# A change to a kernel

A Trainium2 kernel in Tile. Each change is traced through the code before it is run; then its result is given, and at the end why.

## The inputs

From the reference program:

~~~python
D_MODEL = 2048
BATCH = 1
SEQ = 256
DEPTH = 2
N_MIXERS = 2
N_FOX = (DEPTH + 1) // 2
N_SWA = DEPTH // 2
Q_BLOCK = 128
FOX_HEADS = 16
FOX_HEAD_DIM = D_MODEL // FOX_HEADS
FOX_WIDTH = FOX_HEADS * FOX_HEAD_DIM
SWA_HEAD_DIM = 64
SWA_Q_HEADS = D_MODEL // SWA_HEAD_DIM
SWA_KV_HEADS = SWA_Q_HEADS // 8
SWA_GROUP = SWA_Q_HEADS // SWA_KV_HEADS
SWA_WINDOW = 128
ROPE_THETA = 500000.0
ROPE_DIM = SWA_HEAD_DIM // 4
D_FF = 5632
CONV_WIDTH = 3
DEEPNORM_ALPHA = (2.0 * DEPTH) ** 0.25
DEEPNORM_BETA = (8.0 * DEPTH) ** -0.25
LN_EPS = 1e-5
ADA_SCALE = 0.2
MAX_POS_OFFSET = 4096
kernel_name = "hybrid_fox_swa_sink_convffn_deepnorm_adaln"
_drawn_inputs = setup_inputs
def setup_inputs(seed: int = 0) -> dict:
    key = jax.random.key(seed)
    ks = jax.random.split(key, 20)
    f32 = jnp.float32
    n = lambda k, shape, s: (jax.random.normal(k, shape, f32) * s)
    D = D_MODEL
    x = n(ks[0], (BATCH, SEQ, D), 1.0)
    c = n(ks[1], (BATCH, D), 1.0)
    offset = jax.random.randint(ks[2], (BATCH, 1), 0, MAX_POS_OFFSET, dtype=jnp.int32)
    positions = (offset + jnp.arange(SEQ, dtype=jnp.int32)[None, :]).astype(jnp.int32)
    fox_w_in = n(ks[3], (N_FOX, D, 3 * FOX_WIDTH + FOX_HEADS), D ** -0.5)
    fox_b_f = n(ks[4], (N_FOX, FOX_HEADS), 0.1)
    fox_w_o = n(ks[5], (N_FOX, FOX_WIDTH, D), FOX_WIDTH ** -0.5 * DEEPNORM_BETA)
    swa_w_in = n(ks[6], (N_SWA, D, (SWA_Q_HEADS + 2 * SWA_KV_HEADS) * SWA_HEAD_DIM), D ** -0.5)
    swa_sinks = n(ks[7], (N_SWA, SWA_Q_HEADS), 0.5)
    swa_w_o = n(ks[8], (N_SWA, SWA_Q_HEADS * SWA_HEAD_DIM, D), (SWA_Q_HEADS * SWA_HEAD_DIM) ** -0.5 * DEEPNORM_BETA)
    ada_w = n(ks[9], (DEPTH, D, 6 * D), ADA_SCALE * D ** -0.5)
    ada_b = n(ks[10], (DEPTH, 6 * D), 0.02)
    ffn_w_up = n(ks[11], (DEPTH, D, 2 * D_FF), D ** -0.5)
    ffn_conv_w = n(ks[12], (DEPTH, CONV_WIDTH, 2 * D_FF), CONV_WIDTH ** -0.5)
    ffn_conv_b = n(ks[13], (DEPTH, 2 * D_FF), 0.02)
    ffn_w_down = n(ks[14], (DEPTH, D_FF, D), D_FF ** -0.5 * DEEPNORM_BETA)
    ln_mix_g = 1.0 + n(ks[15], (DEPTH, D), 0.02)
    ln_mix_b = n(ks[16], (DEPTH, D), 0.02)
    ln_ffn_g = 1.0 + n(ks[17], (DEPTH, D), 0.02)
    ln_ffn_b = n(ks[18], (DEPTH, D), 0.02)
    return {"x": x, "c": c, "positions": positions,
            "fox_w_in": fox_w_in, "fox_b_f": fox_b_f, "fox_w_o": fox_w_o,
            "swa_w_in": swa_w_in, "swa_sinks": swa_sinks, "swa_w_o": swa_w_o,
            "ada_w": ada_w, "ada_b": ada_b,
            "ffn_w_up": ffn_w_up, "ffn_conv_w": ffn_conv_w, "ffn_conv_b": ffn_conv_b, "ffn_w_down": ffn_w_down,
            "ln_mix_g": ln_mix_g, "ln_mix_b": ln_mix_b, "ln_ffn_g": ln_ffn_g, "ln_ffn_b": ln_ffn_b}
def setup_inputs(seed=0):
    import zlib
    import numpy as np
    out = dict(_drawn_inputs(seed))
    spreads = {}
    factors = {'fox_b_f': 6.275, 'swa_sinks': 8.0, 'ada_b': 2.834, 'ffn_conv_b': 6.378}
    for name, (base, spread) in spreads.items():
        noise = np.random.default_rng([zlib.crc32(name.encode()), seed]).standard_normal(out[name].shape)
        drawn = base * np.exp(spread * noise) if base else spread * noise
        out[name] = __import__('jax').numpy.asarray(drawn.astype(out[name].dtype))
    for name, factor in factors.items():
        out[name] = (out[name] * factor).astype(out[name].dtype)
    return out
~~~

## The kernel

This version passes the check below. Parts that the changes do not touch are left out, as marked.

~~~python
import math
from contextlib import ExitStack
import numpy as np
import concourse.bass as bass
import concourse.tile as tile
from concourse import mybir
from concourse._compat import with_exitstack
F32 = mybir.dt.float32
F32R = mybir.dt.float32r
I32 = mybir.dt.int32
AF = mybir.ActivationFunctionType
ALU = mybir.AluOpType
AX = mybir.AxisListType
P = 128
D = 2048
S = 256
NT = S // P
KC = D // P
DEPTH = 2
FH = 16
FW = 2048
SQ = 32
SKV = 4
SG = SQ // SKV
DH2 = 64
DFF = 5632
CW = 3
ALPHA = (2.0 * DEPTH) ** 0.25
EPS = 1e-5
ROPE_DIM = 16
ROPE_THETA = 500000.0
NEG = -1.0e30
WB = 512
UK = 4
@with_exitstack
def hybrid_trunk(ctx: ExitStack, tc: tile.TileContext, a: dict, out: bass.AP):
    nc = tc.nc
    if []:
        ctx.enter_context(tc.manual_schedule(engines={getattr(mybir.EngineType, e) for e in []}))
    f32 = lambda t: t.bitcast(F32)
    cst = ctx.enter_context(tc.tile_pool(name="cst", bufs=1))
    wp = ctx.enter_context(tc.tile_pool(name="wp", bufs=10))
    hl = ctx.enter_context(tc.tile_pool(name="hl", bufs=4))
    gp = ctx.enter_context(tc.tile_pool(name="gp", bufs=24))
    tp = ctx.enter_context(tc.tile_pool(name="tp", bufs=4))
    sp = ctx.enter_context(tc.tile_pool(name="sp", bufs=4))
    psp = ctx.enter_context(tc.tile_pool(name="psp", bufs=8, space=bass.MemoryType.PSUM))
    def wtile(name="w"):
        return wp.tile([P, 2, WB], F32, tag="w", name=name)
    def gtile(name="g"):
        return gp.tile([P, 2, S], F32R, tag="g", name=name)
    def ttile(name="t"):
        return tp.tile([P, 2 * S], F32, tag="t", name=name)
    def bank(name="sm"):
        return psp.tile([P, 512], F32, tag="ps", name=name)
    def w_banks():
        return [bank("ws").rearrange("p (a s) -> p a s", a=2) for _ in range(2)]
    def x_banks():
        return [bank("xs") for _ in range(NT)]
    def mm(o, lhsT, rhs, start=False, stop=False, **kw):
        return nc.tensor.matmul(o, lhsT, rhs, start=start, stop=stop, **kw)
    def pin(ins, on=True):
        if on:
            tc.keep_in_program_order(ins)
    def split(h, l, src):
        nc.scalar.copy(h, src)
        nc.vector.tensor_tensor(l, src, f32(h), op=ALU.subtract)
    def split_v(h, l, src):
        nc.vector.tensor_copy(h, src)
        nc.vector.tensor_tensor(l, src, f32(h), op=ALU.subtract)
    rows0 = ttile("rows0").rearrange("p (a b) -> p a b", b=P)
    NADA = 6 * KC
# ... lines 73 to 75 left out
    ident = cst.tile([P, P], F32, name="ident")
# ... lines 77 to 79 left out
    ones = cst.tile([P, P], F32, name="ones")
    nc.gpsimd.memset(ones, 1.0)
    mask = cst.tile([P, 3, P], F32, name="mask")
# ... lines 83 to 87 left out
    sel = cst.tile([P, 2, FH], F32, name="sel")
# ... lines 89 to 93 left out
    x = cst.tile([P, NT, D], F32, name="x")
    csil = cst.tile([KC, P], F32, name="csil")
    nc.scalar.activation(csil, rows0[:KC, 0, :], AF.Silu)
    cact = cst.tile([P, KC], F32, name="cact")
# ... lines 98 to 100 left out
    acol = cst.tile([P, DEPTH, NADA], F32, name="acol")
# ... lines 102 to 104 left out
    NF = 2 * DFF // P
    HR = ROPE_DIM // 2
    lcol = cst.tile([P, 4, DEPTH, KC], F32, name="lcol")
    ccol = cst.tile([P, DEPTH, CW + 1, NF], F32, name="ccol")
    sink = cst.tile([P, SQ], F32, name="sink")
    nsink = cst.tile([P, SQ], F32, name="nsink")
    sint = cst.tile([P, NT, HR], F32, name="sint")
    cost = cst.tile([P, NT, HR], F32, name="cost")
    def columns():
        r = ttile("rows").rearrange("p (a b) -> p a b", b=P)
        for l in range(1, DEPTH):
            nc.gpsimd.dma_start(r[:NADA, l, :], adab[l])
        for q, nm in enumerate(("ln_mix_g", "ln_mix_b", "ln_ffn_g", "ln_ffn_b")):
            nc.gpsimd.dma_start(r[q * 32:(q + 1) * 32, 0, :], a[nm].rearrange("l (r p) -> (l r) p", p=P))
        yield
        for l in range(1, DEPTH):
            pt = bank()
            nc.tensor.transpose(pt[:, :NADA], r[:NADA, l, :], ident[:NADA, :NADA])
            yield
            nc.vector.tensor_copy(acol[:, l, :], pt[:, :NADA])
        pt = bank()
        nc.tensor.transpose(pt[:, :P], r[:, 0, :], ident)
        yield
        nc.vector.tensor_copy(lcol.rearrange("p a b c -> p (a b c)"), pt[:, :P])
        for l in range(DEPTH):
            r = ttile("rows").rearrange("p (a b) -> p a b", b=P)
            for j in range(CW):
                nc.gpsimd.dma_start(r[:NF, j, :], a["ffn_conv_w"][l, j].rearrange("(r p) -> r p", p=P))
            nc.gpsimd.dma_start(r[:NF, CW, :], a["ffn_conv_b"][l].rearrange("(r p) -> r p", p=P))
            yield
            pt = bank()
            for j in range(CW + 1):
                nc.tensor.transpose(pt[:, j * NF:(j + 1) * NF], r[:NF, j, :], ident[:NF, :NF])
            yield
            nc.vector.tensor_copy(ccol[:, l].rearrange("p a b -> p (a b)"), pt[:, :(CW + 1) * NF])
    def rotary():
        nc.gpsimd.dma_start(sink, a["swa_sinks"][0].partition_broadcast(P))
        posr = cst.tile([NT, P], I32, name="posr")
        nc.gpsimd.dma_start(posr, a["positions"].rearrange("b (t p) -> (b t) p", p=P))
        yield
        nc.vector.tensor_scalar_mul(nsink, sink, -1.0)
        posf = cst.tile([NT, P], F32, name="posf")
        nc.vector.tensor_copy(posf, posr)
        yield
        pt = bank()
        nc.tensor.transpose(pt[:, :NT], posf, ident[:NT, :NT])
        yield
        posc = cst.tile([P, NT], F32, name="posc")
        nc.vector.tensor_copy(posc, pt[:, :NT])
        inv = [float(np.float32(ROPE_THETA ** (-2.0 * i / ROPE_DIM))) for i in range(HR)]
        ang = cst.tile([P, NT, HR], F32, name="ang")
        for i in range(HR):
            nc.vector.tensor_scalar_mul(ang[:, :, i], posc, inv[i])
        nturn = cst.tile([P, NT, HR], F32, name="nturn")
        nint = cst.tile([P, NT, HR], I32, name="nint")
        nc.vector.tensor_scalar_mul(nturn, ang, 1.0 / (2.0 * math.pi))
        nc.vector.tensor_copy(nint, nturn)
        nc.vector.tensor_copy(nturn, nint)
        c1 = 6.28125
        c2 = float(np.float32(np.floor((2 * math.pi - c1) * 2 ** 21) / 2 ** 21))
        c3 = 2 * math.pi - c1 - c2
        for cc in (c1, c2, c3):
            nc.vector.scalar_tensor_tensor(ang, nturn, -cc, ang, op0=ALU.mult, op1=ALU.add)
        PI = float(np.nextafter(np.float32(math.pi), np.float32(0)))
        nc.vector.tensor_scalar(ang, ang, PI, -PI, op0=ALU.min, op1=ALU.max)
        nc.vector.scalar_tensor_tensor(nturn, ang, -1.0, ang, op0=ALU.mult, op1=ALU.max)
        nc.vector.tensor_scalar(nturn, nturn, -1.0, 0.5 * math.pi, op0=ALU.mult, op1=ALU.add)
        yield
        nc.scalar.activation(sint, ang, AF.Sin)
        nc.scalar.activation(cost, nturn, AF.Sin)
    feeds, post, work = [], [], []
    def then(fn):
        work.append(fn)
        if len(work) == 1 and not ahead[0]:
            settle()
    ahead = [0]
    def settle(left=0):
        while work and (ahead[0] > left or not left):
            f = work.pop(0)
            rest(f, *work)
            f()
    def rest(*items):
        n = 0
        for f in items:
            if f in residuals:
                residuals[f]()
                n += 1
            elif f in weights:
                n += 1
            if n > 2 - (items[0] not in weights):
                return
    residuals, weights = {}, set()
    def defer(gen):
        post.append(gen)
    def run_post():
        for g in list(post):
            if next(g, post) is post:
                post.remove(g)
    def flush():
        while post:
            run_post()
    def stream(wsrc, row0, col, ks, use):
        for kc in ks[::2]:
            r0 = (row0 + kc) * P
            w = wtile()
            pin(nc.sync.dma_start(w, wsrc[r0:r0 + 2 * P, col:col + WB].rearrange("(k p) f -> p k f", p=P)), False)
            h = hl.tile([P, 2, WB], F32R, tag="wh", name="wh")
            l = hl.tile([P, 2, WB], F32R, tag="wl", name="wl")
            pin(nc.scalar.copy(h, w), False)
            def go(kc=kc, h=h, l=l):
                ahead[0] -= 1
                run_post()
                use(kc, h, l)
                if feeds:
                    feeds.pop(0)()
                tick()
            def residual_(w=w, h=h, l=l, go=go):
                pin(nc.vector.tensor_tensor(l, w, f32(h), op=ALU.subtract), False)
                del residuals[go]
            ahead[0] += 1
            weights.add(go)
            residuals[go] = residual_
            work.append(go)
            settle(2)
    def x_mm(ps, kc, h, l, stat, last, first=0, ts=range(NT)):
        for t in ts:
            for i in range(2):
                xh, xl = stat(kc + i, t)
                mm(ps[t], xh, h[:, i, :], start=kc + i == first)
                mm(ps[t], xh, l[:, i, :])
                mm(ps[t], xl, h[:, i, :], stop=kc + i == last)
    def x_mm_end(ps, stat, nk, n):
        kept = []
        def use(kc, h, l):
            end = kc >= nk - 2 * n
            x_mm(ps, kc, h, l, stat, nk - 1, ts=(0,) if end else range(NT))
            if end:
                kept.append((kc, h, l))
            if kc + 2 >= nk:
                for e in kept:
                    x_mm(ps, *e, stat, nk - 1, ts=(1,))
        return use
    def w_mm(ps, kc, h, l, last=KC - 1, first=0):
        for i in range(2):
            for f in range(4):
                o = ps[f // 2][:, f % 2, :]
                wh, wl = h[:, i, f * P:(f + 1) * P], l[:, i, f * P:(f + 1) * P]
                mm(o, wh, hH[:, kc + i, :], start=kc + i == first and f % 2 == 0, skip_group_check=True)
                mm(o, wh, hL[:, kc + i, :], skip_group_check=True)
                mm(o, wl, hH[:, kc + i, :], stop=kc + i == last, skip_group_check=True)
    def x_stationary(wsrc, col, k0, nk, stat, end=0):
        ps = x_banks()
        use = x_mm_end(ps, stat, nk, end) if end else lambda kc, h, l: x_mm(ps, kc, h, l, stat, nk - 1)
        stream(wsrc, k0, col, list(range(nk)), use)
        return ps
    def w_stationary(wsrc, col):
        ps = w_banks()
        stream(wsrc, 0, col, list(range(KC)), lambda kc, h, l: w_mm(ps, kc, h, l))
        return ps
    bg = {"wait": [], "run": [], "n": 0, "at": 0, "gap": 1}
    def later(gens, lag=1):
        bg["wait"].extend((g, lag) for g in gens)
    def step():
        bg["n"] += 1
        for e in list(bg["run"]):
            e[1] += 1
            if e[1] % e[2] == 0 and next(e[0], bg) is bg:
                bg["run"].remove(e)
        if bg["wait"] and bg["n"] >= bg["at"]:
            g, lag = bg["wait"].pop(0)
            bg["at"] = bg["n"] + bg["gap"]
            if next(g, bg) is not bg:
                bg["run"].append([g, 0, lag])
    def drain():
        while bg["wait"] or bg["run"]:
            step()
    def tick():
        ada_tick()
        if not feeds:
            step()
# ... lines 285 to 288 left out
    held = []
    HELD = {(0,4):False,(1,4):False}
    def ada_vector(l, v):
        row = v % 3 == 2
        if (l, v) in HELD and HELD[l, v]:
            q = [cst.tile([P, 512], F32, tag=f"ha{i}", name="ha") for i in range(4)]
            part = lambda c, n: q[c // 512][:, c % 512:c % 512 + n]
            step_ = 512
        else:
            acc = cst.tile([P, D], F32, tag="acc", name="acc")
# ... lines 299 to 315 left out
        if row:
# ... lines 317 to 319 left out
            g = cst.tile([P, D], F32, tag="gate", name="gate")
# ... lines 321 to 327 left out
        ps = []
        def sums():
            ps.append(bank())
            for k in range(KC):
                pin(mm(ps[0][:, k:k + 1], part(k * P, P), ones[:, 0:1], start=True, stop=True))
        def finish():
            cv = cst.tile([P, KC], F32, tag=f"cv{v}", name="cv")
            pin(nc.vector.scalar_tensor_tensor(cv, ps[0][:, :KC], 1.0 if v % 3 else 0.0,
                                               acol[:, l, v * KC:(v + 1) * KC], op0=ALU.add, op1=ALU.add), True)
            cols[l, v] = cv
# ... lines 338 to 346 left out
    def release():
        for s_, _ in held:
            s_()
        for _, f_ in held:
            f_()
        held.clear()
        ada["held"] = False
    def ada_step():
        if ada["gen"] is None:
            if not ada_list or ada.get("held"):
                return
            ada["gen"] = ada_vector(*ada_list.pop(0))
        if next(ada["gen"], ada) is ada:
            ada["gen"] = None
    def ada_tick():
        ada["debt"] += ada["rate"]
        while ada["debt"] >= 1.0:
            ada["debt"] -= 1.0
            ada_step()
    def ada_need(l, v):
        while (l, v) not in cols and (l, v) not in gates and (l, v) not in ready_cols:
            ada_step()
    hH = cst.tile([P, KC, S], F32R, name="hH")
    hL = cst.tile([P, KC, S], F32R, name="hL")
    cst.tile([P, 24], F32, name="gap")
    def mod_turn(k, n=1):
        ps = [bank() for _ in range(n)]
        os = []
        for j in range(2):
            o = ps[j % n][:, j // n * S:(j // n + 1) * S]
            for t in range(NT):
                nc.tensor.transpose(o[:, t * P:(t + 1) * P], x[:, t, (k + j) * P:(k + j + 1) * P], ident)
            os.append(o)
        return os
    def mod_pair(G, B, k, ps, fast=False):
        tmp = ttile()
        if fast:
            for j in range(2):
                o = tmp[:, j * S:(j + 1) * S]
                g, b = G[:, k + j:k + j + 1], B[:, k + j:k + j + 1]
                nc.scalar.activation(hH[:, k + j, :], ps[j], AF.Identity, bias=b, scale=g)
                nc.vector.tensor_scalar(o, ps[j], g, b, op0=ALU.mult, op1=ALU.add)
                nc.vector.tensor_tensor(hL[:, k + j, :], o, f32(hH[:, k + j, :]), op=ALU.subtract)
            return
        nc.scalar.activation(tmp[:, :S], ps[0], AF.Identity, bias=B[:, k:k + 1], scale=G[:, k:k + 1])
        nc.vector.tensor_scalar(tmp[:, S:], ps[1], G[:, k + 1:k + 2], B[:, k + 1:k + 2],
                                op0=ALU.mult, op1=ALU.add)
        split(hH[:, k:k + 2, :], hL[:, k:k + 2, :], tmp.rearrange("p (j s) -> p j s", j=2))
    def hstat(kc, t):
        return hH[:, kc, t * P:(t + 1) * P], hL[:, kc, t * P:(t + 1) * P]
    def modulate(G, B, norm):
        def feed(k):
            if k % 4 == 0:
                norm(k // 4)
            mod_pair(G, B, k, mod_turn(k, 2), k < 4)
        feeds.extend([lambda k=k: feed(k) for k in range(0, KC, 2)])
        for _ in range(2):
            feeds.pop(0)()
    def opening(plan, proj):
        CB = 2 * P
        QK = 1024 // CB
        for v in range(2):
            cols[0, v] = cst.tile([P, KC], F32, tag=f"cv{v}", name="cv")
        def sums(cb, v, acc, ps):
            for kq in range(0, KC, QK):
                w = wp.tile([P, QK, CB], F32, tag="w", name="wo")
                nc.sync.dma_start(w, a["ada_w"][0, kq * P:(kq + QK) * P, v * D + cb * CB:v * D + (cb + 1) * CB]
                                  .rearrange("(k p) f -> p k f", p=P))
                for k in range(QK):
                    kc = kq + k
                    if kc % 8 >= 8 - 1:
                        for j in range(2):
                            c = 2 * v + j
                            mm(ps[:, c:c + 1], w[:, k, j * P:(j + 1) * P], cact[:, kc:kc + 1],
                               start=c == 0 and kc == 8 - 1, skip_group_check=True)
                    elif kc < 2:
                        nc.vector.tensor_scalar_mul(acc[:, v, k % 2, :], w[:, k, :], cact[:, kc:kc + 1])
                    else:
                        nc.vector.scalar_tensor_tensor(acc[:, v, k % 2, :], w[:, k, :], cact[:, kc:kc + 1],
                                                       acc[:, v, k % 2, :], op0=ALU.mult, op1=ALU.add)
                yield
        accs = cst.tile([P, D], F32, tag="acc", name="oacc").rearrange("p (c v q f) -> p c v q f", c=2, v=2, q=2)
        for cb, items in enumerate(plan):
            k = 2 * cb
            todo = [(*it, part) for it in items for part in range(3)]
            n = len(todo)
            if cb == D // CB:
                for it in todo:
                    proj(*it)
                break
            acc = accs[:, cb % 2]
            ps = bank("cps")
            steps = [g for v in range(2) for g in [sums(cb, v, acc, ps)] * (KC // QK)]
            for i, g in enumerate(steps):
                if i == 0 and cb % 2 == 0:
                    c = slice(cb * CB, (cb + 2) * CB)
                    nc.sync.dma_start(x[:, :, c], a["x"][0][:, c].rearrange("(t p) d -> p t d", p=P))
                next(g)
                while todo and n - len(todo) < (i + 1) * n // len(steps):
                    proj(*todo.pop(0))
            for c in range(4):
                for q in range(2):
                    mm(ps[:, c:c + 1], acc[:, c // 2, q, c % 2 * P:(c % 2 + 1) * P], ones[:, 0:1],
                       stop=q == 1, skip_group_check=True)
            tps = mod_turn(k)
            for v in range(2):
                nc.vector.scalar_tensor_tensor(cols[0, v][:, k:k + 2], ps[:, 2 * v:2 * v + 2], float(v),
                                               acol[:, 0, v * KC + k:v * KC + k + 2], op0=ALU.add, op1=ALU.add)
            mod_pair(cols[0, 1], cols[0, 0], k, tps)
    stats = cst.tile([P, NT, D // 512, nc.vector.BN_STATS_DIM], F32, name="stats")
    mhalf = cst.tile([P, 1], F32, name="mhalf")
    nc.gpsimd.memset(mhalf, -0.5)
    moments = [None] * NT
    def residual(ps, d, gate, last):
        for t in range(NT):
            tmp = ttile()
            nc.vector.tensor_tensor(tmp, ps[t], gate[:, d * 512:(d + 1) * 512], op=ALU.mult)
            xs = x[:, t, d * 512:(d + 1) * 512]
            nc.vector.tensor_tensor(xs, xs, tmp, op=ALU.add)
            if last:
                nc.vector.bn_stats(stats[:, t, d, :], xs)
                if d == D // 512 - 1:
                    mv = sp.tile([P, 2], F32, tag="mv", name="mv")
                    nc.vector.bn_aggr(mv, stats[:, t].rearrange("p a b -> p (a b)"))
                    rs = sp.tile([P, 2], F32, tag="rs", name="rs")
# ... lines 472 to 478 left out
    def normalise(d):
        for t in range(NT):
            mu, rs, nm = moments[t]
            xs = x[:, t, d * 512:(d + 1) * 512]
            if t == 0:
                nc.scalar.activation(xs, xs, AF.Identity, scale=rs, bias=nm)
            else:
                nc.vector.tensor_scalar(xs, xs, mu, rs, op0=ALU.subtract, op1=ALU.mult)
    def ln_rows(name, l):
        gb, bb = [], []
        for c in range(0, D, D // 2):
            for b, nm in ((gb, "_g"), (bb, "_b")):
                w = wtile("ln")
                nc.sync.dma_start(w.rearrange("p a f -> p (a f)"), a[name + nm][l, c:c + D // 2].partition_broadcast(P))
                b += [w[:, 0, :], w[:, 1, :]]
        return gb, bb
    def affine(name, l):
        gb, bb = ln_rows(name, l)
        yield
        for d in range(D // 512):
            c = slice(d * 512, (d + 1) * 512)
            for t in range(NT):
                pin(nc.vector.scalar_tensor_tensor(x[:, t, c], x[:, t, c], ALPHA, gb[d], op0=ALU.mult, op1=ALU.mult))
                pin(nc.vector.scalar_tensor_tensor(x[:, t, c], bb[d], ALPHA, x[:, t, c], op0=ALU.mult, op1=ALU.add))
                yield
    def scaled():
        for d in range(D // 512):
            nc.scalar.mul(x[:, :, d * 512:(d + 1) * 512], x[:, :, d * 512:(d + 1) * 512], ALPHA)
            yield
    def merged(l, v, lng, lnb, ll):
        sh, sc = cols[l, v], cols[l, v + 1]
        G = sp.tile([P, KC], F32, tag="G", name="G")
        B = sp.tile([P, KC], F32, tag="B", name="B")
        nc.vector.tensor_tensor(G, sc, lcol[:, lng, ll, :], op=ALU.mult)
        nc.vector.tensor_tensor(B, sc, lcol[:, lnb, ll, :], op=ALU.mult)
        nc.vector.tensor_tensor(B, B, sh, op=ALU.add)
        return G, B
    def probs(S_ps, skc=None, nskc=None):
        regs = ((0, P), (P, 3 * P))
        nm = sp.tile([P, 2], F32, tag="nm", name="nm")
        pr = f32(gtile("pr")).rearrange("p a b -> p (a b)")[:, :3 * P]
        ss = sp.tile([P, 2], F32, tag="ss", name="ss")
# ... lines 521 to 528 left out
        if skc is not None:
            es = sp.tile([P, 2], F32, tag="es", name="es")
# ... lines 531 to 536 left out
    def attend(scores, o_halves, rr, v, sinks=()):
        sps = bank("S")
        scores(sps)
        yield
        pr = probs(sps, *sinks)
        yield
        tps = bank("T")
        for b in range(3):
            nc.tensor.transpose(tps[:, b * P:(b + 1) * P], pr[:, b * P:(b + 1) * P], ident)
        pT = f32(gtile("pT")).rearrange("p a b -> p (a b)")[:, :3 * P]
        nc.scalar.copy(pT, tps[:, :3 * P])
        yield
        ops = bank("o")
        for b, (d0, s0, s1) in enumerate(((0, 0, 2 * P), (P, 2 * P, 3 * P))):
            mm(ops[:, d0:S], v(b), pT[:, s0:s1], start=b == 0, stop=b == 1, skip_group_check=True)
        oh, ol = o_halves()
        split(oh, ol, ops[rr, :S])
    def o_tile(kc):
        if kc >= KC - 4:
            return hH[:, kc, :], hL[:, kc, :]
        g = gtile("oT")
        return g[:, 0, :], g[:, 1, :]
    def out_proj(oT, full, w_o, l):
        def stat(kc, t):
            while kc not in full:
                step()
            return oT[kc][0][:, t * P:(t + 1) * P], oT[kc][1][:, t * P:(t + 1) * P]
        ps = {d: x_banks() for d in range(2)}
        def part(d, ks):
            use = x_mm_end(ps[d], stat, KC, 2) if d == D // WB - 1 else                 lambda kc, h, l_: x_mm(ps[d], kc, h, l_, stat, KC - 1)
            stream(w_o, 0, d * WB, ks, use)
        for i, ks in enumerate((range(0, 8), range(8, 12))):
            then(lambda i=i: ada.update(rate=((1.4,1.4,1.8,1.8), (0.9,)*4)[l][i]))
            for d in range(2):
                part(d, list(ks))
        then(lambda: ada_need(l, 2))
        for d in range(D // WB):
            if d < 2:
                part(d, list(range(12, KC)))
            else:
                then(lambda d=d: ada.update(rate=((1.4,1.4,1.8,1.8), (0.9,)*4)[l][d]))
                ps[d] = x_banks()
                part(d, list(range(KC)))
            then(lambda d=d: defer(residual(ps[d], d, gates[l, 2], True)))
        then(lambda: (flush(), ada.update(gate_free=True)))
    def fox(l, j):
        w_in, w_o = a["fox_w_in"][j], a["fox_w_o"][j]
        scale = float(P) ** -0.5
        A0, Bm = cst.tile([P, S], F32, name="A0"), gtile("Bm")[:, 0, :]
        bfc = cst.tile([P, 1], F32, name="bfc")
        nc.gpsimd.memset(bfc, 0.0)
        for b in range(4):
            nc.sync.dma_start(bfc[32 * b:32 * b + FH, :], a["fox_b_f"][j:j + 1].rearrange("l h -> h l"))
        wf = wp.tile([P, KC, FH], F32, tag="w", name="wf")
        nc.sync.dma_start(wf, w_in[:, 3 * FW:3 * FW + FH].rearrange("(k p) f -> p k f", p=P))
        fh, fl = ([gtile(n).rearrange("p a b -> p (a b)").rearrange("p (k f) -> p k f", f=P) for _ in range(4)]
                  for n in ("fh", "fl"))
        for q in range(4):
            nc.gpsimd.memset(f32(fh[q]), 0.0)
            nc.gpsimd.memset(f32(fl[q]), 0.0)
            src = wf[:, q * 4:(q + 1) * 4, :]
            for b in range(4):
                bs = slice(32 * b, 32 * b + FH)
                split_v(fh[q][:, :, bs], fl[q][:, :, bs], src)
        def forget():
            lg = bank("lg")
            for kc in range(KC):
                wh, wl = fh[kc // 4][:, kc % 4, :], fl[kc // 4][:, kc % 4, :]
                mm(lg[:, :S], wh, hH[:, kc, :], start=kc == 0)
                mm(lg[:, :S], wh, hL[:, kc, :])
                mm(lg[:, :S], wl, hH[:, kc, :], stop=kc == KC - 1)
            yield
            ze, cc = ttile("ze"), ttile("cc")
            z, e, cum = ze[:, :S], ze[:, S:], cc[:, :S]
            nc.vector.tensor_scalar_add(z, lg[:, :S], bfc)
            nc.vector.scalar_tensor_tensor(e, z, -1.0, z, op0=ALU.mult, op1=ALU.max)
            nc.scalar.activation(e, e, AF.Exp, scale=-1.0)
            nc.scalar.activation(e, e, AF.Ln, bias=1.0)
            yield
            nc.vector.scalar_tensor_tensor(z, z, 0.0, e, op0=ALU.min, op1=ALU.subtract)
            nc.gpsimd.memset(e, 1.0)
            nc.vector.tensor_tensor_scan(cum, e, z, 0.0, op0=ALU.mult, op1=ALU.add)
            cH = gtile("cH")[:, 0, :]
            nc.vector.tensor_copy(cH, cum)
            nc.vector.tensor_tensor(z, cum, f32(cH), op=ALU.subtract)
            nc.gpsimd.memset(A0, 0.0)
            nc.gpsimd.memset(f32(Bm), 1.0)
            nc.vector.tensor_copy(A0[64:64 + FH, :], f32(cH)[64:64 + FH, :])
            nc.vector.tensor_copy(A0[96:96 + FH, :], z[96:96 + FH, :])
            nc.vector.tensor_scalar_mul(Bm[0:FH, :], f32(cH)[0:FH, :], -1.0)
            nc.vector.tensor_scalar_mul(Bm[32:32 + FH, :], z[32:32 + FH, :], -1.0)
            ready.append(True)
        ready = []
        oT, full = {}, set()
        def evac_v(ps, V, then, old):
            for t in range(NT):
                v = f32(gtile("v")).rearrange("p a b -> p (a b)")
                if old:
                    nc.vector.tensor_tensor(v, ps[t], old[t], op=ALU.add)
                else:
                    nc.scalar.copy(v, ps[t])
                V.append(v)
                yield
            later(then, 2)
        def evac_qk(ps, part, qk, old):
            for b in range(2):
                src = ps[b]
                if old:
                    src = ttile("sum").rearrange("p (a s) -> p a s", a=2)
                    nc.vector.tensor_tensor(src, ps[b], old[b].rearrange("p (a s) -> p a s", a=2), op=ALU.add)
                th, tl = gtile("qh"), gtile("ql")
                if part == 0:
                    nc.scalar.mul(th, src, scale)
                    nc.vector.scalar_tensor_tensor(tl, src, scale, f32(th), op0=ALU.mult, op1=ALU.subtract)
                else:
                    split(th, tl, src)
                qk.append((th, tl))
                yield
        def head(blk, hh, q, k, V):
            h = blk * 4 + hh
            assert ready
            qh, ql = (i[:, hh % 2, :] for i in q[hh // 2])
            kh, kl = (i[:, hh % 2, :] for i in k[hh // 2])
            A = gtile("A")[:, 0, :]
            if True:
                nc.scalar.activation(A, A0, AF.Identity, scale=sel[:, 0, h:h + 1], bias=sel[:, 1, h:h + 1])
            else:
                nc.vector.tensor_scalar(A, A0, sel[:, 0, h:h + 1], sel[:, 1, h:h + 1],
                                        op0=ALU.mult, op1=ALU.add)
            yield
            def scores(sps):
                for r in range(2):
                    o = sps[:, r * P:(r + 1) * P + r * P]
                    qs = slice(r * P, (r + 1) * P)
                    ks = slice(0, (r + 1) * P)
                    mm(o, A[:, qs], Bm[:, ks], start=True, skip_group_check=True)
                    mm(o, qh[:, qs], kh[:, ks], skip_group_check=True)
                    mm(o, qh[:, qs], kl[:, ks], skip_group_check=True)
                    mm(o, ql[:, qs], kh[:, ks], stop=True, skip_group_check=True)
            def o_halves():
                oT[h] = o_tile(h)
                full.add(h)
                return oT[h]
            hs = slice(hh * P, (hh + 1) * P)
            yield from attend(scores, o_halves, slice(0, P), lambda b: V[b][:, hs])
        TC = KC // 2
        plan = [[], [(0, 0)], [(0, 1)], [(0, 2)], [(0, 3), (1, 0)], [(1, 1), (1, 2)], [(1, 3), (1, 4)], [(1, 5), (1, 6)], [(1, 7)]]
        done, banks, old = {}, {}, {}
        last = {}
        for items in plan:
            for blk, k2 in items:
                last[blk] = 2 * k2 + 1
        def first_block(blk, k2, part):
            if part == 0 and blk not in banks:
                def change():
                    for b, ps in banks.items():
                        if b not in old:
                            old[b] = []
                            for i, p in enumerate(ps):
                                g = [f32(gtile("part")).rearrange("p a b -> p (a b)") for _ in range(2)]
                                for gi, pi in zip(g, p):
                                    nc.scalar.copy(gi, pi if i == 2 else pi.rearrange("p a s -> p (a s)"))
                                old[b].append(g)
                    banks[blk] = w_banks(), w_banks(), x_banks()
                then(change)
            k = 2 * k2
            def use(kc, h, l):
                if part < 2:
                    w_mm(banks[blk][part], kc, h, l, last[blk])
                else:
                    x_mm(banks[blk][part], kc, h, l, hstat, last[blk])
            stream(w_in, 0, part * FW + blk * WB, [k, k + 1], use)
            done[blk] = k + 2
        opening(plan, first_block)
        settle()
        later([forget(), columns(), rotary(), scaled()])
        for blk, rate in zip((1,0,2,3), (.9,1.1,1.2,1.4)):
            then(lambda rate=rate: ada.update(rate=rate))
            q, k, V = [], [], []
            n = done.get(blk, 0)
            def more(part, banks_, mul):
                if n == KC:
                    return banks[blk][part]
                ps = banks_()
                stream(w_in, 0, part * FW + blk * WB, list(range(n, KC)), lambda kc, h, l: mul(ps, kc, h, l, n))
                return ps
            o = old.get(blk, [None] * 3)
            wm = lambda ps, kc, h, l, n: w_mm(ps, kc, h, l, first=n)
            pq = more(0, w_banks, wm)
            then(lambda ps=pq, q=q, o=o: defer(evac_qk(ps, 0, q, o[0])))
            pk = more(1, w_banks, wm)
            then(lambda ps=pk, k=k, o=o: defer(evac_qk(ps, 1, k, o[1])))
            pv = more(2, x_banks, lambda ps, kc, h, l, n: x_mm(ps, kc, h, l, hstat, KC - 1, first=n))
            then(lambda ps=pv, V=V, o=o, hs=[head(blk, hh, q, k, V) for hh in range(4)]: defer(evac_v(ps, V, hs, o[2])))
        out_proj(oT, full, w_o, l)
    def rope(t, buf, nh):
        t1, t2, t3 = (tp.tile([P, SG, HR], F32, tag=n, bufs=1, name=n)[:, :nh, :] for n in ("r1", "r2", "r3"))
        a1, a2 = buf[:, :, 0:HR], buf[:, :, HR:2 * HR]
        cs = cost[:, t:t + 1, :].broadcast_to([P, nh, HR])
        sn = sint[:, t:t + 1, :].broadcast_to([P, nh, HR])
        nc.vector.tensor_tensor(t1, a1, sn, op=ALU.mult)
        nc.vector.tensor_tensor(t2, a2, sn, op=ALU.mult)
        nc.vector.tensor_tensor(t3, a1, cs, op=ALU.mult)
        nc.vector.tensor_tensor(a2, a2, cs, op=ALU.mult)
        nc.vector.tensor_tensor(a1, t3, t2, op=ALU.subtract)
        nc.vector.tensor_tensor(a2, a2, t1, op=ALU.add)
    def swa(l, j):
        w_in, w_o = a["swa_w_in"][j], a["swa_w_o"][j]
        KOFF = SQ * DH2
        kT = [[gtile("kT") for _ in range(SKV // 2)] for _ in range(2)]
        Vg = wtile("V")
        V = [Vg[:, t, :(SKV + 2) * DH2] for t in range(NT)]
# ... lines 749 to 802 left out
            def scores(sps):
                for r in range(2):
                    o = sps[:, r * P:(r + 1) * P + r * P]
                    qs = slice(r * P, (r + 1) * P)
                    ks = slice(0, (r + 1) * P)
                    mm(o, q[:, qs], kh[:, ks], start=True, skip_group_check=True)
                    mm(o, q[:, qs], kl[:, ks], stop=True, skip_group_check=True)
            def o_halves():
                kc = h // 2
                if e % 2 == 0:
                    oT[kc] = o_tile(kc)
                else:
                    full.add(kc)
                return oT[kc][0][rr, :], oT[kc][1][rr, :]
            yield from attend(scores, o_halves, rr, lambda b: V[b][:, (g + 1 - e % 2) * DH2:(g + 3 - e % 2) * DH2],
                              (sink[:, h:h + 1], nsink[:, h:h + 1]))
        ps = x_stationary(w_in, KOFF, 0, KC, hstat)
# ... lines 820 to 826 left out
    def conv_ffn(l):
        w_up, w_dn = a["ffn_w_up"][l], a["ffn_w_down"][l]
        NB = DFF // WB
        cw = lambda j, f: ccol[:, l, j, f:f + 1]
        def conv(pf, f):
            u = tp.tile([P, S], F32, tag="u", bufs=3, name="u")
            nc.scalar.activation(u, pf, AF.Identity, bias=cw(CW, f), scale=cw(2, f))
            nc.vector.scalar_tensor_tensor(u[:, 1:], pf[:, :S - 1], cw(1, f), u[:, 1:],
                                           op0=ALU.mult, op1=ALU.add)
            nc.vector.scalar_tensor_tensor(u[:, 2:], pf[:, :S - 2], cw(0, f), u[:, 2:],
                                           op0=ALU.mult, op1=ALU.add)
            return u
        def evac(ps, f0, then):
            u = None
            for f in range(5):
                v = conv(ps[f // 2][:, f % 2, :], f0 + f) if f < 4 else None
                if u is not None:
                    then(f - 1, u)
                u = v
                yield
                yield
        def silu(sil):
            def f_(f, u):
                nc.scalar.activation(sil[f // 2][:, (f % 2) * S:(f % 2 + 1) * S], u, AF.Silu)
            return f_
        def gated(sil, gT):
            def f_(f, u):
                nc.vector.tensor_tensor(u, u, sil[f // 2][:, (f % 2) * S:(f % 2 + 1) * S], op=ALU.mult)
                g = gtile("gT")
                split(g[:, 0, :], g[:, 1, :], u)
                gT.append(g)
            return f_
# ... lines 859 to 868 left out
            def stat(kc, t, gT=gT):
                while kc >= len(gT):
                    run_post()
                return gT[kc][:, 0, t * P:(t + 1) * P], gT[kc][:, 1, t * P:(t + 1) * P]
            def ready(si=si):
                if si == 0:
                    drain()
                ada_need(l, 5)
                ada["rate"] = (0.6, 0.4)[l]
# ... lines 878 to 882 left out
    def between(l, v, g, b, name, ll):
        ada_need(l, v)
        ada_need(l, v + 1)
        release()
        modulate(*merged(l, v, g, b, ll), normalise)
        later([affine(name, ll)])
# ... lines 889 to 894 left out
        then(lambda l=l: between(l, 3, 0, 1, "ln_mix", l))
# ... lines 896 to 899 left out
    for t in range(NT):
        mu, rs, _ = moments[t]
        for d in range(D // 512):
            c = slice(d * 512, (d + 1) * 512)
            nc.vector.scalar_tensor_tensor(x[:, t, c], x[:, t, c], mu, gb[d], op0=ALU.subtract, op1=ALU.mult)
            nc.vector.scalar_tensor_tensor(x[:, t, c], x[:, t, c], rs, bb[d], op0=ALU.mult, op1=ALU.add)
            nc.sync.dma_start(ov[:, t, c], x[:, t, c])
_INS = ["x", "c", "positions", "fox_w_in", "fox_b_f", "fox_w_o", "swa_w_in", "swa_sinks", "swa_w_o",
        "ada_w", "ada_b", "ffn_w_up", "ffn_conv_w", "ffn_conv_b", "ffn_w_down",
        "ln_mix_g", "ln_mix_b", "ln_ffn_g", "ln_ffn_b"]
def kernel(**inputs):
    import numpy as _np
    import concourse.bacc as _bacc
    import concourse.tile as _tile
    from concourse import mybir as _mybir
    from concourse.bass_utils import run_bass_kernel_spmd as _run
    nc = _bacc.Bacc("TRN2", target_bir_lowering=False, num_devices=1)
    arrays, args = {}, {}
    for name in _INS:
        v = _np.ascontiguousarray(inputs[name])
        arrays[f"in_{name}_dram"] = v
        args[name] = nc.dram_tensor(f"in_{name}_dram", v.shape, _mybir.dt.from_np(v.dtype),
                                    kind="ExternalInput").ap()
    out = nc.dram_tensor("out_0_dram", (1, S, D), F32, kind="ExternalOutput").ap()
    with _tile.TileContext(nc) as tc:
        hybrid_trunk(tc, args, out)
    r = _run(nc, [arrays], core_ids=[0])
    return r.results[0]["out_0_dram"]
~~~

## The check

Each version is built for the chip and then run in the instruction-level simulator with its race detector on. The run must end, and the outputs must be finite and agree with the reference within bounds. A version can fail by a data race, a semaphore race, a deadlock, NaN or inf, wrong values, a read of memory that it has not written, or a refusal by the build. The simulator fills memory that was never written with NaN and refuses most reads of bytes that still belong to an earlier tile. Tile gives a tile its slot at its first write; tiles of one tag take their slots in the order in which the code first writes them, while other ready work may be reordered; a deadlock over slots is found when the kernel is built.

## Change 1, to the kernel above

~~~diff
--- before.py
+++ after.py
@@ -41,7 +41,7 @@
     cst = ctx.enter_context(tc.tile_pool(name="cst", bufs=1))
     wp = ctx.enter_context(tc.tile_pool(name="wp", bufs=10))
     hl = ctx.enter_context(tc.tile_pool(name="hl", bufs=4))
-    gp = ctx.enter_context(tc.tile_pool(name="gp", bufs=24))
+    gp = ctx.enter_context(tc.tile_pool(name="gp", bufs=31))
     tp = ctx.enter_context(tc.tile_pool(name="tp", bufs=4))
     sp = ctx.enter_context(tc.tile_pool(name="sp", bufs=4))
     psp = ctx.enter_context(tc.tile_pool(name="psp", bufs=8, space=bass.MemoryType.PSUM))
@@ -402,25 +402,26 @@
         feeds.extend([lambda k=k: feed(k) for k in range(0, KC, 2)])
         for _ in range(2):
             feeds.pop(0)()
-    def opening(plan, proj):
+    def opening(plan, proj, also):
         CB = 2 * P
         QK = 1024 // CB
         for v in range(2):
             cols[0, v] = cst.tile([P, KC], F32, tag=f"cv{v}", name="cv")
         def sums(cb, v, acc, ps):
+            pe = 8 - (3 if cb == 0 else 0)
             for kq in range(0, KC, QK):
                 w = wp.tile([P, QK, CB], F32, tag="w", name="wo")
                 nc.sync.dma_start(w, a["ada_w"][0, kq * P:(kq + QK) * P, v * D + cb * CB:v * D + (cb + 1) * CB]
                                   .rearrange("(k p) f -> p k f", p=P))
                 for k in range(QK):
                     kc = kq + k
-                    if kc % 8 >= 8 - 1:
+                    if kc % 8 >= pe:
                         for j in range(2):
                             c = 2 * v + j
                             mm(ps[:, c:c + 1], w[:, k, j * P:(j + 1) * P], cact[:, kc:kc + 1],
-                               start=c == 0 and kc == 8 - 1, skip_group_check=True)
+                               start=c == 0 and kc == pe, skip_group_check=True)
                     elif kc < 2:
-                        nc.vector.tensor_scalar_mul(acc[:, v, k % 2, :], w[:, k, :], cact[:, kc:kc + 1])
+                        nc.gpsimd.tensor_scalar_mul(acc[:, v, k % 2, :], w[:, k, :], cact[:, kc:kc + 1])
                     else:
                         nc.vector.scalar_tensor_tensor(acc[:, v, k % 2, :], w[:, k, :], cact[:, kc:kc + 1],
                                                        acc[:, v, k % 2, :], op0=ALU.mult, op1=ALU.add)
@@ -436,6 +437,7 @@
                 break
             acc = accs[:, cb % 2]
             ps = bank("cps")
+            also.get(cb, lambda: None)()
             steps = [g for v in range(2) for g in [sums(cb, v, acc, ps)] * (KC // QK)]
             for i, g in enumerate(steps):
                 if i == 0 and cb % 2 == 0:
@@ -447,7 +449,7 @@
             for c in range(4):
                 for q in range(2):
                     mm(ps[:, c:c + 1], acc[:, c // 2, q, c % 2 * P:(c % 2 + 1) * P], ones[:, 0:1],
-                       stop=q == 1, skip_group_check=True)
+                       start=cb > 0 and c == q == 0, stop=q == 1, skip_group_check=True)
             tps = mod_turn(k)
             for v in range(2):
                 nc.vector.scalar_tensor_tensor(cols[0, v][:, k:k + 2], ps[:, 2 * v:2 * v + 2], float(v),
@@ -584,24 +586,28 @@
         scale = float(P) ** -0.5
         A0, Bm = cst.tile([P, S], F32, name="A0"), gtile("Bm")[:, 0, :]
         bfc = cst.tile([P, 1], F32, name="bfc")
+        wf = cst.tile([P, KC, FH], F32, name="wf")
         nc.gpsimd.memset(bfc, 0.0)
-        for b in range(4):
-            nc.sync.dma_start(bfc[32 * b:32 * b + FH, :], a["fox_b_f"][j:j + 1].rearrange("l h -> h l"))
-        wf = wp.tile([P, KC, FH], F32, tag="w", name="wf")
-        nc.sync.dma_start(wf, w_in[:, 3 * FW:3 * FW + FH].rearrange("(k p) f -> p k f", p=P))
-        fh, fl = ([gtile(n).rearrange("p a b -> p (a b)").rearrange("p (k f) -> p k f", f=P) for _ in range(4)]
-                  for n in ("fh", "fl"))
-        for q in range(4):
-            nc.gpsimd.memset(f32(fh[q]), 0.0)
-            nc.gpsimd.memset(f32(fl[q]), 0.0)
-            src = wf[:, q * 4:(q + 1) * 4, :]
+        def forget_load():
             for b in range(4):
-                bs = slice(32 * b, 32 * b + FH)
-                split_v(fh[q][:, :, bs], fl[q][:, :, bs], src)
+                nc.sync.dma_start(bfc[32 * b:32 * b + FH, :], a["fox_b_f"][j:j + 1].rearrange("l h -> h l"))
+            nc.sync.dma_start(wf, w_in[:, 3 * FW:3 * FW + FH].rearrange("(k p) f -> p k f", p=P))
+        fh, fl = [], []
+        def forget_split():
+            KH = KC // 2
+            for q in range(2):
+                src = wf[:, q * KH:(q + 1) * KH, :].unsqueeze(2).broadcast_to([P, KH, P // FH, FH])
+                h = hl.tile([P, 2, WB], F32R, tag="wh", name="fh")
+                l = hl.tile([P, 2, WB], F32R, tag="wl", name="fl")
+                ho, lo = (i.rearrange("p a (k r f) -> p (a k) r f", r=P // FH, f=FH) for i in (h, l))
+                nc.scalar.copy(ho, src)
+                nc.vector.tensor_tensor(lo, src, f32(ho), op=ALU.subtract)
+                fh.append(h.rearrange("p a (k f) -> p (a k) f", f=P))
+                fl.append(l.rearrange("p a (k f) -> p (a k) f", f=P))
         def forget():
             lg = bank("lg")
             for kc in range(KC):
-                wh, wl = fh[kc // 4][:, kc % 4, :], fl[kc // 4][:, kc % 4, :]
+                wh, wl = fh[kc // 8][:, kc % 8, :], fl[kc // 8][:, kc % 8, :]
                 mm(lg[:, :S], wh, hH[:, kc, :], start=kc == 0)
                 mm(lg[:, :S], wh, hL[:, kc, :])
                 mm(lg[:, :S], wl, hH[:, kc, :], stop=kc == KC - 1)
@@ -629,21 +635,24 @@
         ready = []
         oT, full = {}, set()
         def evac_v(ps, V, then, old):
+            ps = ps()
             for t in range(NT):
-                v = f32(gtile("v")).rearrange("p a b -> p (a b)")
                 if old:
-                    nc.vector.tensor_tensor(v, ps[t], old[t], op=ALU.add)
+                    v = old[t]
+                    nc.vector.tensor_tensor(v, ps[t], v, op=ALU.add)
                 else:
+                    v = f32(gtile("v")).rearrange("p a b -> p (a b)")
                     nc.scalar.copy(v, ps[t])
                 V.append(v)
                 yield
             later(then, 2)
         def evac_qk(ps, part, qk, old):
+            ps = ps()
             for b in range(2):
                 src = ps[b]
                 if old:
-                    src = ttile("sum").rearrange("p (a s) -> p a s", a=2)
-                    nc.vector.tensor_tensor(src, ps[b], old[b].rearrange("p (a s) -> p a s", a=2), op=ALU.add)
+                    src = old[b].rearrange("p (a s) -> p a s", a=2)
+                    nc.vector.tensor_tensor(src, ps[b], src, op=ALU.add)
                 th, tl = gtile("qh"), gtile("ql")
                 if part == 0:
                     nc.scalar.mul(th, src, scale)
@@ -680,47 +689,50 @@
             hs = slice(hh * P, (hh + 1) * P)
             yield from attend(scores, o_halves, slice(0, P), lambda b: V[b][:, hs])
         TC = KC // 2
-        plan = [[], [(0, 0)], [(0, 1)], [(0, 2)], [(0, 3), (1, 0)], [(1, 1), (1, 2)], [(1, 3), (1, 4)], [(1, 5), (1, 6)], [(1, 7)]]
-        done, banks, old = {}, {}, {}
-        last = {}
-        for items in plan:
-            for blk, k2 in items:
-                last[blk] = 2 * k2 + 1
+        plan = [[], [(3, 0), (2, 0)], [(2, 1), (1, 0)], [(1, 1), (1, 2)], [(1, 3), (0, 0)],
+                [(0, 1), (0, 2)], [(0, 3), (0, 4)], [(0, 5), (0, 6)], [(0, 7)]]
+        done, banks, old, first, spare = {}, {}, {}, {}, []
+        items = [it for step_ in plan for it in step_]
+        until = {it: nxt is not None and nxt[0] != it[0] for it, nxt in zip(items, items[1:] + [None])}
         def first_block(blk, k2, part):
-            if part == 0 and blk not in banks:
-                def change():
-                    for b, ps in banks.items():
-                        if b not in old:
-                            old[b] = []
-                            for i, p in enumerate(ps):
-                                g = [f32(gtile("part")).rearrange("p a b -> p (a b)") for _ in range(2)]
-                                for gi, pi in zip(g, p):
-                                    nc.scalar.copy(gi, pi if i == 2 else pi.rearrange("p a s -> p (a s)"))
-                                old[b].append(g)
-                    banks[blk] = w_banks(), w_banks(), x_banks()
-                then(change)
             k = 2 * k2
             def use(kc, h, l):
-                if part < 2:
-                    w_mm(banks[blk][part], kc, h, l, last[blk])
-                else:
-                    x_mm(banks[blk][part], kc, h, l, hstat, last[blk])
+                if (blk, part) not in banks:
+                    banks[blk, part] = x_banks() if part == 2 else w_banks()
+                    first[blk, part] = k
+                ps, leaves = banks[blk, part], until[blk, k2]
+                args = (kc, h, l) if part < 2 else (kc, h, l, hstat)
+                (w_mm if part < 2 else x_mm)(ps, *args, k + 1 if leaves else KC - 1, first=first[blk, part])
+                if leaves:
+                    old[blk, part] = []
+                    if blk == 1 and part == 0:
+                        spare.append(cst.tile([P, D], F32, tag="gate", name="spare"))
+                    for i, p in enumerate(ps):
+                        if blk == 1 and part < 2:
+                            c = (part * 2 + i) * 512
+                            g = spare[0][:, c:c + 512]
+                        else:
+                            g = f32(gtile("part").rearrange("p a b -> p (a b)"))
+                        nc.scalar.copy(g, p if part == 2 else p.rearrange("p a s -> p (a s)"))
+                        old[blk, part].append(g)
+                    del banks[blk, part]
             stream(w_in, 0, part * FW + blk * WB, [k, k + 1], use)
             done[blk] = k + 2
-        opening(plan, first_block)
+        opening(plan, first_block, {6: forget_load})
         settle()
+        forget_split()
         later([forget(), columns(), rotary(), scaled()])
-        for blk, rate in zip((1,0,2,3), (.9,1.1,1.2,1.4)):
+        for blk, rate in zip(range(4), (1.0, 1.3, 1.5, 1.6)):
             then(lambda rate=rate: ada.update(rate=rate))
             q, k, V = [], [], []
             n = done.get(blk, 0)
-            def more(part, banks_, mul):
+            def more(part, banks_, mul, blk=blk, n=n):
                 if n == KC:
-                    return banks[blk][part]
+                    return lambda: banks[blk, part]
                 ps = banks_()
                 stream(w_in, 0, part * FW + blk * WB, list(range(n, KC)), lambda kc, h, l: mul(ps, kc, h, l, n))
-                return ps
-            o = old.get(blk, [None] * 3)
+                return lambda: ps
+            o = [old.get((blk, part)) for part in range(3)]
             wm = lambda ps, kc, h, l, n: w_mm(ps, kc, h, l, first=n)
             pq = more(0, w_banks, wm)
             then(lambda ps=pq, q=q, o=o: defer(evac_qk(ps, 0, q, o[0])))
@@ -913,7 +925,7 @@
     import concourse.tile as _tile
     from concourse import mybir as _mybir
     from concourse.bass_utils import run_bass_kernel_spmd as _run
-    nc = _bacc.Bacc("TRN2", target_bir_lowering=False, num_devices=1)
+    nc = _bacc.Bacc("TRN2", target_bir_lowering=False, num_devices=1, dynamic_dma_scratch_size=1024)
     arrays, args = {}, {}
     for name in _INS:
         v = _np.ascontiguousarray(inputs[name])
~~~

### Trace

1. The hunks, in order.
- `gp` bufs 24 to 31: tag "g", 2 KiB slots.
- `sums`: `pe` is 5 for cb 0 and 8 otherwise; it sets the `start` flag on bank "cps". The first `acc` writes move to GpSimd.
- `also.get(cb)`: `forget_load` is issued at cb 6.
- Closing column matmuls: `start=cb > 0 and c == q == 0`.
- `wf` moves to `cst`. `fh` and `fl` move from 8 "g" tiles to 2 "wh" and 2 "wl" slots of `hl`, indexed `kc // 8`.
- `evac_v` and `evac_qk`: `ps()` is lazy, and the sums go in place into `old`.
- New plan, `until`, banks per (blk, part), `spare` under tag "gate".
- Block order 0..3, new rates, `more` returns lambdas.
- `dynamic_dma_scratch_size=1024`.

2. SBUF bytes per partition. wp 10×4096=40960. hl 2 tags×4×4096=32768. gp 31×2048=63488. tp: "t" 8192, "u" 3072, r1–r3 768, together 12032. sp: about 7 tags×4 slots of 32 to 64 B, near 1200. cst: ident 512, ones 512, mask 1536, sel 128, x 16384, csil 512, cact 64, acol 768, lcol 512, ccol 2816, sink/nsink 256, sint/cost 128, rotary tiles about 1300, acc 8192, gate 8192, cv up to 384, hH/hL 32768, gap 96, stats about 200, A0 1024, wf 1024, small ones 64, together about 77400. The sum is about 227800. The limit with a 1024 B scratch is about 228200. The printed tiles fit by roughly 400 B. Tiles in the omitted lines cannot be added, so the margin stays open.

3. Descriptor scratch. The Trainium skill, "Debugging Trainium Hangs", says that too many descriptors for the SBUF carveout on the Pool queue hang. The printed GpSimd DMAs are `r[:NADA, l, :]` (96 rows), `r[q*32:...]` (32), `r[:NF, j, :]` (88), `sink` (128 rows of 128 B) and `posr`. At 16 B a descriptor, 1024 B on 16 ring partitions is 16 KiB, or 1024 descriptors. The largest DMA needs 128 plus completions, and the four conv rows in flight need about 400. That fits.

4. Bank "cps" flags. cb 0: PE takes kc 5,6,7,13,14,15. The first matmul is v=0, j=0, c=0, kc=5 with start. It clears the bank's bits, so columns 1..3 overwrite on first touch and then accumulate. The closing matmuls have no start at cb 0 and add `acc`. cb≥1: `kc % 8 >= 8` never holds, so `acc` takes all 16 kc. The closing c=0, q=0 matmul starts; c=1..3 with q=0 overwrite and q=1 adds. This is the one-start idiom of the Trainium skill, "PSUM — Partial Sum Buffer". kc 0 and 1 write `acc[:, v, 0]` and `acc[:, v, 1]` before any read, in both cases.

5. `nc.gpsimd.tensor_scalar_mul` takes `w`, `cact` and `acc`, all fp32 in SBUF, with no PSUM operand. Its Pool neighbours write the other half `k % 2` or the other `v`, and each core stays on its own partitions. Tile orders it against the DVE reader and the earlier PE read of `acc`.

6. The plan. items: (3,0),(2,0),(2,1),(1,0),(1,1),(1,2),(1,3),(0,0)…(0,7). `until` is true at (3,0), (2,1), (1,3). For (0,7) `nxt` is None, and stop comes from `KC - 1` at k+1=15. done: blk3=2, blk2=4, blk1=8, blk0=16. Step cb uses k2 ≤ cb−1: cb1 uses 0, cb2 up to 1, cb3 up to 2, cb4 up to 3, cb5 up to 2, cb7 up to 6, cb8 uses 7. `mod_pair` of step cb−1 has written those `hH` chunks, and deferred `use` calls only run later. `first` is 0 for every block. `more` resumes at n with `first=n` on new banks, so every kc is counted once.

7. PSUM slots in the opening. Each part of a leaving item is copied out and deleted in its own `use`. The next block's banks are first written after that, part by part, so at most 6 block banks are live. "cps" and the `mod_turn` bank make 8, and both are released inside the step.

8. `old` and `spare`. `settle()` empties `work` before `o = [old.get(...)]`, so all entries exist. blk 0 gets None and reads `banks[0, part]` lazily; those entries are never deleted. `spare[0]` is made at (1, part 0), and part 1 follows in `work` order. Columns are 0, 512, 1024, 1536, within 2048. The single "gate" slot is read last by `evac_qk` of blk 1, and the in-place add is full overlap, PSUM plus SBUF. The gate of `ada_vector` is written in omitted lines. With `debt` growing by 1.0 then 1.3 per weight tile, blk 1's q and k tiles (4 each) come early in the stream.

9. "g" slots. After the opening these are live: `Bm` once written, blk3 6, blk2 6, blk1 2 (V only), which is 14 old tiles. blk 0 adds qh/ql 8 and V 2: 24. `Bm` and `cH` make 26, and `cH` is short-lived. Heads add A, pr, pT and oT. blk 1's evac of q adds 4 after 4 weight tiles, and k adds 4 more after 8. Heads are queued behind forget, columns, rotary and scaled, one start per step, each with lag 2. With blk 0's q/k still held, blk 1's q gives 25+4=29 plus A tiles, and k gives 33 unless blk 0's tiles have gone. Head 0 starts near step 5 and scores two steps later; head 3 scores near step 10. k's evac starts after tile 8 and advances one b per tile. The count touches 31 near steps 8–10. A blocked ACT `th` write needs PE scores that need A tiles, which are written in code order. Heads 0 and 1 hold A before that point and free q[0] and k[0], 4 tiles. The shortage can resolve, with little margin.

10. `forget_split`. `src` is [P,8,8,16] with a zero step on r. `ho` is (a k)=2×4, r=8, f=16, and 512=4×8×16. Every column is written, and `fh[q][:, kc % 8, :]` is 128 columns of kc=8q+i. Heads now repeat every 16 partitions. Rows 16..31 carry finite logits with `bfc`=0 instead of zeros. Only rows 0:16, 32:48, 64:80 and 96:112 are read into `A0` and `Bm`, and they are unchanged. `wf` and `bfc` are loaded at cb 6, after the memset and before these reads.

11. `hl` slots and the "lg" bank. `fh` and `fl` hold 2 of 4 slots until `forget` runs. blk 0 streams nothing: its three `then` calls defer the evacs at once. `ps = banks_()` of blk 1 is written at the first `go`, after `run_post` has read one bank of each part. `settle(2)` runs that `go` at the third stream tile, while two "wh" slots remain for tiles 1 and 2. Go 1 needs only tile 1; its `tick` steps `forget`, whose matmuls free `fh`. For banks, 6 are held, 3 are freed by the first `run_post`, and blk 1's 2 plus "lg" fit. `rest` may issue the residual of tile 3 on DVE before go 1's evacs, and it blocks on an "wl" slot. "ws" has 2 free banks at once, and "lg" needs one freed by blk 0's evac, which uses ACT reads and DVE for `tl`; the V bank is freed by an ACT copy alone. Tile may reorder ready work, so the cycle opens.

12. Weighing. Flags, indices and values trace as correct, and no fault is certain on every schedule. The possible faults rank as follows: a slot deadlock on "g" or "wl" (steps 9, 11), then SBUF space (step 2). The riskiest new access is the no-start accumulation in "cps", closed by `start=cb > 0 and c == q == 0`. The forecast is a pass.

Verdict before the run: it passes the check (chance of passing: 62 in 100).

### Result

The version passed the check. It also gave the right result on a Trainium2 chip.

## Why change 1 passed

A near version deadlocked:

~~~text
DeadlockException: Deadlock detected!
Tile A_2352 (needed by I-2353, InstActivation from kernel.py::674) is waiting for a slot of tag 'g' of pool 'gp' (bufs=31); all of that tag's slots are held by Bm_132, part_1021, part_1023, part_1068, part_1070, part_1096, part_1098, part_292, part_294, part_341, part_343, part_371, part_373, part_544, part_546, part_591, part_593, part_619, part_621, qh_1998, qh_2002, qh_2093, qh_2097, ql_1999, ql_2003, ql_2094, ql_2098, ql_2245, ql_2294, v_2006, v_2101.
[cut]
~~~

From that version to this one (the hunks that bear on the fault; 4 others are left out):

~~~diff
--- before.py
+++ after.py
@@ -652,10 +652,7 @@
                 src = ps[b]
                 if old:
-                    src = ttile("sum").rearrange("p (a s) -> p a s", a=2)
-                    th = old[b].rearrange("p (a s) -> p a s", a=2)
-                    nc.vector.tensor_tensor(src, ps[b], f32(th), op=ALU.add)
-                else:
-                    th = gtile("qh")
-                tl = gtile("ql")
+                    src = old[b].rearrange("p (a s) -> p a s", a=2)
+                    nc.vector.tensor_tensor(src, ps[b], src, op=ALU.add)
+                th, tl = gtile("qh"), gtile("ql")
                 if part == 0:
                     nc.scalar.mul(th, src, scale)
@@ -695,5 +692,5 @@
         plan = [[], [(3, 0), (2, 0)], [(2, 1), (1, 0)], [(1, 1), (1, 2)], [(1, 3), (0, 0)],
                 [(0, 1), (0, 2)], [(0, 3), (0, 4)], [(0, 5), (0, 6)], [(0, 7)]]
-        done, banks, old, first = {}, {}, {}, {}
+        done, banks, old, first, spare = {}, {}, {}, {}, []
         items = [it for step_ in plan for it in step_]
         until = {it: nxt is not None and nxt[0] != it[0] for it, nxt in zip(items, items[1:] + [None])}
@@ -709,7 +706,13 @@
                 if leaves:
                     old[blk, part] = []
-                    for p in ps:
-                        g = gtile("part").rearrange("p a b -> p (a b)")
-                        nc.scalar.copy(f32(g), p if part == 2 else p.rearrange("p a s -> p (a s)"))
+                    if blk == 1 and part == 0:
+                        spare.append(cst.tile([P, D], F32, tag="gate", name="spare"))
+                    for i, p in enumerate(ps):
+                        if blk == 1 and part < 2:
+                            c = (part * 2 + i) * 512
+                            g = spare[0][:, c:c + 512]
+                        else:
+                            g = f32(gtile("part").rearrange("p a b -> p (a b)"))
+                        nc.scalar.copy(g, p if part == 2 else p.rearrange("p a s -> p (a s)"))
                         old[blk, part].append(g)
                     del banks[blk, part]
~~~

The tightest place is the slot count of tag 'g' in `gp` (`bufs=31`) when the heads of block 0 start. A tile holds its slot from first write to last access, and a cycle over slots is found at build. The count comes from the code and the message.

In the near version every leaving bank went to `gtile("part")`. Blocks 3, 2 and 1 park 3 parts × 2 banks each, 18 tiles. The message lists them, with `Bm_132`, 4 `qh`, 6 `ql` and 2 `v`: 18+1+4+6+2 = 31. Four `ql` and all `qh` belong to block 0. `ql_2245` and `ql_2294` are likely block 1's q. `A_2352` gets no slot, so that head's `scores` never run and its q and k are never released.

Here `if blk == 1 and part < 2` copies four banks into `spare[0][:, c:c + 512]` under tag "gate". That leaves 14 `part` tiles. At the same point this version holds 14+1+8+2 = 25, plus 4 for block 1's q, since `th, tl = gtile("qh"), gtile("ql")` always takes two tiles: 29. Two slots stay free for `A`. The version also gave the right result on the chip.

The trace in hindsight. Step 9 decided it. Its counts hold: 14 old tiles and 29 with block 1's q. It left the margin open; its "blk1 2 (V only)" already credits `spare`, seen in step 8, with four slots.

Step 7 holds: `mod_pair`, the last call of the step, reads the `mod_turn` bank, and `cols` reads "cps" just before it. Step 8 is false in "1.0 then 1.3 per weight tile": block 0 streams no tile and `work` is empty, so `then` sets 1.0 and 1.3 at once, and block 1's first tile already runs at 1.3. Step 11's "3 are freed by the first `run_post`" holds.

The result settles the SBUF fit (step 2), the descriptor scratch (step 3) and the "wl" cycle (step 11). Steps 2 and 8 rested on left-out lines. Step 3's ring size and step 9's head timing were guesses.

To carry over. When a change parks partial sums in tiles of a shared pool tag, count that tag's live tiles at the point where the first consumer needs a new tile of the same tag (here `A`). The count must leave a slot free where the held tiles are released only after that consumer runs.
